# A change to a kernel

A Trainium2 kernel in raw Bass. Each change is traced through the code before it is run; then its result is given, and at the end why.

## The inputs

From the reference program:

~~~python
D_MODEL = 1024
BATCH = 1
SEQ = 512
DEPTH = 1
DEC_BATCH = 8
DEC_SEQ = 16
PAST_LEN = 128
CHUNK = 64
N_HEADS = 8
HEAD_DIM = 64
V_DIM = 2 * HEAD_DIM
QK_WIDTH = N_HEADS * 2 * HEAD_DIM
ATTN_WIDTH = N_HEADS * V_DIM
ATTN_SCALE = HEAD_DIM ** -0.5
Q_BLOCK = 128
C_CONV = D_MODEL
CONV_K = 31
SPLITS = [QK_WIDTH, 2 * QK_WIDTH, 2 * QK_WIDTH + ATTN_WIDTH, 2 * QK_WIDTH + ATTN_WIDTH + 2 * C_CONV]
W_IN_COLS = SPLITS[-1] + 2 * D_MODEL
PEER_HEADS = 8
N_KEYS = 128
N_EXPERTS = N_KEYS * N_KEYS
PEER_TOPK = 16
D_KEY = 256
D_KEY_HALF = D_KEY // 2
PEER_BLOCK = 128
EPS = 1e-6
NEG_INF = -1e30
kernel_name = "chunk_causal_diffattn_conformer_peer"
_drawn_inputs = setup_inputs
def setup_inputs(seed: int = 0) -> dict:
    key = jax.random.key(seed)
    ks = jax.random.split(key, 32)
    f32 = jnp.float32
    def nrm(k, shape, scale):
        return jax.random.normal(k, shape, f32) * scale
    L = DEPTH
    return {
        "x_prompt": nrm(ks[0], (BATCH, SEQ, D_MODEL), 1.0),
        "x_sample": nrm(ks[1], (DEC_BATCH, DEC_SEQ, D_MODEL), 1.0),
        "cache_k": nrm(ks[2], (L, DEC_BATCH, PAST_LEN, N_HEADS, 2, HEAD_DIM), 1.0),
        "cache_v": nrm(ks[3], (L, DEC_BATCH, PAST_LEN, N_HEADS, V_DIM), 1.0),
        "cache_conv": nrm(ks[4], (L, DEC_BATCH, CONV_K - 1, C_CONV), 1.0),
        "g_mix": 1.0 + nrm(ks[5], (L, D_MODEL), 0.02),
        "w_in": nrm(ks[6], (L, D_MODEL, W_IN_COLS), D_MODEL ** -0.5),
        "b_gate": nrm(ks[7], (L, 2 * D_MODEL), 0.01),
        "g_qn": 1.0 + nrm(ks[8], (L, HEAD_DIM), 0.02),
        "g_kn": 1.0 + nrm(ks[9], (L, HEAD_DIM), 0.02),
        "lam_q1": nrm(ks[10], (L, HEAD_DIM), 0.1),
        "lam_k1": nrm(ks[11], (L, HEAD_DIM), 0.1),
        "lam_q2": nrm(ks[12], (L, HEAD_DIM), 0.1),
        "lam_k2": nrm(ks[13], (L, HEAD_DIM), 0.1),
        "g_sub": 1.0 + nrm(ks[14], (L, V_DIM), 0.02),
        "w_attn_out": nrm(ks[15], (L, ATTN_WIDTH, D_MODEL), ATTN_WIDTH ** -0.5),
        "w_dw": nrm(ks[16], (L, CONV_K, 1, C_CONV), CONV_K ** -0.5),
        "b_dw": nrm(ks[17], (L, C_CONV), 0.01),
        "g_cln": 1.0 + nrm(ks[18], (L, C_CONV), 0.02),
        "b_cln": nrm(ks[19], (L, C_CONV), 0.01),
        "w_conv_out": nrm(ks[20], (L, C_CONV, D_MODEL), C_CONV ** -0.5),
        "w_out": nrm(ks[21], (L, D_MODEL, D_MODEL), D_MODEL ** -0.5),
        "g_ffn": 1.0 + nrm(ks[22], (L, D_MODEL), 0.02),
        "w_pq": nrm(ks[23], (L, D_MODEL, PEER_HEADS * D_KEY), D_MODEL ** -0.5),
        "sub_keys": nrm(ks[24], (L, PEER_HEADS, 2, N_KEYS, D_KEY_HALF), D_KEY_HALF ** -0.5),
        "expert_u": nrm(ks[25], (L, N_EXPERTS, D_MODEL), D_MODEL ** -0.5),
        "expert_v": nrm(ks[26], (L, N_EXPERTS, D_MODEL), PEER_HEADS ** -0.5),
    }
def setup_inputs(seed=0):
    import zlib
    import numpy as np
    out = dict(_drawn_inputs(seed))
    spreads = {}
    factors = {'b_gate': 6.527,
     'g_qn': 3.113,
     'lam_q1': 132.067,
     'g_sub': 37.352,
     'b_dw': 3.855,
     'g_cln': 43.871,
     'b_cln': 83.431,
     'lam_q2': 28.728,
     'g_ffn': 16.35,
     'lam_k2': 8.0}
    for name, (base, spread) in spreads.items():
        noise = np.random.default_rng([zlib.crc32(name.encode()), seed]).standard_normal(out[name].shape)
        drawn = base * np.exp(spread * noise) if base else spread * noise
        out[name] = __import__('jax').numpy.asarray(drawn.astype(out[name].dtype))
    for name, factor in factors.items():
        out[name] = (out[name] * factor).astype(out[name].dtype)
    return out
~~~

## The kernel

This version passes the check below. Parts that the changes do not touch are left out, as marked.

~~~python
import math
from contextlib import ExitStack
import concourse.bass as bass
from concourse import mybir
ALU = mybir.AluOpType
ACT = mybir.ActivationFunctionType
AX_X = mybir.AxisListType.X
F32 = mybir.dt.float32
U32 = mybir.dt.uint32
P = 128
D = 1024
DT = D // P
PROMPT = 512
TOK = 640
TILES = TOK // P
# ... lines 16 to 21 left out
TAPS = 31
HIST = TAPS - 1
# ... lines 24 to 27 left out
PH = 8
TOPK = 16
NKEYS = 128
T_OF = (256, 256, STREAMS * NEW)
# ... lines 32 to 40 left out
W_RING = 3
# ... lines 42 to 45 left out
GATHERS = TILES * PH * TOPK
PER_TILE = PH * TOPK
IDX_RING = 4
ROUTES = TILES * PH
C_GMIX, C_BGATE, C_BDW, C_GCLN, C_BCLN, C_GSUB, C_GQ, C_M, C_NM, C_EPS = 0, 8, 24, 32, 40, 48, 49, 51, 52, 53
C_I32, C_DW = 54, 86
COLS = C_DW + DT * TAPS
R_LAM, R_IOTA, R_GFFN = 0, 4 * DH, 4 * DH + TOPK
ROWS = R_GFFN
# ... lines 55 to 73 left out
class Chain:
    def __init__(self, eng, sem):
        self.eng, self.sem, self.n = eng, sem, 0
    def did(self, instruction):
        self.n += 1
        instruction.then_inc(self.sem, 1)
    def settled(self):
        self.eng.wait_ge(self.sem, self.n)
    def restart(self):
        self.settled()
        self.eng.sem_clear(self.sem)
# ... lines 85 to 91 left out
class Weave:
# ... lines 93 to 96 left out
    def go_on(self):
        pieces = 0
        while True:
            if self.route < self.scored and pieces < 2 and self.i >= TOPK * (self.route - 2) + 3 * self.piece - 3:
                self.search(self.route, self.piece)
                self.piece += 1
                pieces += 1
                if self.piece == PIECES:
                    self.route, self.piece = self.route + 1, 0
            elif self.i < min(int(self.due), TOPK * self.route):
                if self.i == PER_TILE * (self.held + 1):
                    self.held += 1
                    self.due = self.i - HOLD
# ... lines 110 to 116 left out
        self.go_on()
        self.due = min(self.due, self.i + 4.0)
    def close(self):
        while self.i < GATHERS:
# ... lines 121 to 127 stand in the diff
COST_ONORM = (1.5, 1.5, 1)
PIECES = 6
ATTEND_STEPS = (19, 19, 19)
class Front:
# ... lines 132 to 139 left out
def walk(do, gather, search, mark=None):
    weave = Weave(gather, search)
    pay = weave.pay
# ... lines 143 to 146 left out
    for g in range(GROUPS):
# ... lines 148 to 153 left out
        for s in range(12):
# ... lines 155 to 160 left out
            elif s < 9:
                do("qk_out", g, s - 1)
            else:
                do("values_out", g, s - 9)
# ... lines 165 to 170 stand in the diff
        do("values_out", g, 3)
        for s in range(ATTEND_STEPS[g]):
            if s < 2 * DT:
                do("diags", g, s // 2, s % 2)
# ... lines 175 to 179 left out
            elif s == 2 * DT:
                do("conv_end", g)
        if mark:
            mark(("attended", g), weave.i)
# ... lines 184 to 207 left out
        def scored(h):
            do("scores_out", g, h)
            weave.scored = PH * FIRST_TILE[g] + (h + 1 if h < PH - 1 else PH * NT[g])
# ... lines 211 to 227 left out
        if mark:
            mark(("routed", g), weave.i)
    weave.close()
    gather(GATHERS)
    gather(GATHERS + 1)
H_AT = 124
def item_of(i):
    tile, q = divmod(i, PER_TILE)
    return i + tile + (q >= H_AT)
def h_item(tile):
# ... lines 238 to 262 stand in the diff
            y_p, y_s, k_p, v_p, c_p, k_s, v_s, c_s):
    def sb(name, n):
        return ctx.enter_context(nc.sbuf_tensor(name, [P, n], F32))
    def sem(name):
        return ctx.enter_context(nc.semaphore(name))
    cols, rows_t, consts, lam, small = sb("cols", COLS), sb("rows", ROWS), sb("consts", 3 * P), sb("lam", 8), sb("small", 96)
    xn_r, qo_r, y_r = sb("xn", 2048), sb("qo", 2048), sb("y", 2048)
    u_r = sb("u", DT * U_T)
    kT_r, v_r = sb("kT", 4096), sb("v", 4096)
    w_r = sb("w", W_RING * 2048)
    uv_r, xs4 = sb("uv", FIRST_SLOTS * 2048), sb("xs4", 4 * D)
    res_r, idx_r = sb("res", IDX_RING * 16), sb("idx", IDX_RING * 16)
    wst_r = sb("wst", 2 * 128)
    work, srch = sb("work", 3072), sb("srch", 1200)
    sq_r, rz_r = sb("sq", 2 * 512), sb("rz", 2 * 512)
    psum = ctx.enter_context(nc.psum_tensor("psum", [P, 8, 512], F32))
    hx = nc.dram_tensor("hx", (TOK, 2 * D), F32).ap()
    scs = nc.dram_tensor("scs", (PH, P, TILES, 2 * NKEYS), F32).ap()
    ident, ones, halves = consts[:, 0:P], consts[:, P:2 * P], consts[:, 2 * P:3 * P]
    by_group = lambda r: [r[:, 0:DT * T].rearrange("p (c t) -> p c t", c=DT) for T in T_OF]
    by_tile = lambda r: [r[:, 0:n * D].rearrange("p (i n) -> p i n", i=n) for n in NT]
# ... lines 284 to 290 stand in the diff
    bd_r = u_r[:, 0:2048]
    bd = bd_r.rearrange("p (s r) -> p s r", s=STREAMS)
    v = v_r[:, :].rearrange("p (i n) -> p i n", i=4)
    v_s_r = y_r[:, 1024:2048]
    us_r = kT_r[:, 0:DT * STREAMS * U_S]
# ... lines 296 to 298 left out
    uv = [r[:, s * 2048:(s + 1) * 2048] for r, n in ((uv_r, FIRST_SLOTS), (v_r, 2), (kT_r, 2), (w_r, W_RING)) for s in range(n)]
    ck = [w_r[:, s * 2048:s * 2048 + 1024].rearrange("p (h t) -> p h t", h=HEADS) for s in range(W_RING)]
    cv = [w_r[:, s * 2048 + 1024:(s + 1) * 2048].rearrange("p (h e) -> p h e", h=HEADS) for s in range(W_RING)]
    xs = xs4[:, :].rearrange("p (j n) -> p j n", j=4)
    sq = [sq_r[:, s * 512:(s + 1) * 512] for s in range(2)]
    rz = [rz_r[:, s * 512:(s + 1) * 512] for s in range(2)]
    res = [res_r[:, 16 * n:16 * n + 16].rearrange("p (j c) -> p j c", j=4) for n in range(IDX_RING)]
    idx = [idx_r[:, 16 * n:16 * n + 16].bitcast(U32) for n in range(IDX_RING)]
    wst = [wst_r[:, s * 128:(s + 1) * 128].rearrange("p (j t) -> p j t", j=4) for s in range(2)]
# ... lines 308 to 326 left out
    gffn = work[:, 0:D]
# ... lines 328 to 335 left out
    a_act = [small[:, 72 + 4 * s:76 + 4 * s] for s in range(2)]
    w4 = small[:, 80:84]
    minus_lam, row_sign, gsub = lam[:, 4:5], lam[:, 5:6], lam[:, 7:8]
    col = lambda c: cols[:, c:c + 1]
    w_dw = cols[:, C_DW:C_DW + DT * TAPS].rearrange("p (c k) -> p c k", c=DT)
# ... lines 341 to 345 left out
    s_lg, s_T = [psum[:, b, 0:256] for b in (4, 5)], [psum[:, b, 0:256] for b in (2, 3)]
    s_o = psum[:, 7, 256:320]
    p_lg = lambda u: psum[:, 2 + u % 3, :]
# ... lines 349 to 355 stand in the diff
    k_stored, v_stored, c_stored, y_stored = [sem(n) for n in ("k_stored", "v_stored", "c_stored", "y_stored")]
    hx_stored = [sem(f"hx_stored{n}") for n in range(TILES)]
    bd_zero, hist_zero, bd_ready, lam_sum, lam_exp, lam_ready = [sem(n) for n in (
        "bd_zero", "hist_zero", "bd_ready", "lam_sum", "lam_exp", "lam_ready")]
    blk_ps, blk_act, blk_dve = sem("blk_ps"), sem("blk_act"), sem("blk_dve")
    sq_ready, sq_used, aux_ps, aux_read, root_ready, rz_used = [sem(n) for n in ("sq_ready", "sq_used", "aux_ps", "aux_read", "root_ready", "rz_used")]
    xn_ready, gate_ready, tap, tail_kept, diag_made, diag_used, conv_ps, conv_added = [sem(n) for n in (
        "xn_ready", "gate_ready", "tap", "tail_kept", "diag_made", "diag_used", "conv_ps", "conv_added")]
    s_ps, s_max, s_exp, s_prob, s_pT, s_pTs, s_out, s_done = [sem("s_" + n) for n in (
        "logits", "max_ready", "exp_ready", "probs", "probsT_ps", "probsT", "out_ps", "out_done")]
    p_ps, p_max, p_exp, p_prob, p_pT, p_pTs, p_out, p_done, p_masked = [sem("p_" + n) for n in (
        "logits", "max_ready", "exp_ready", "probs", "probsT_ps", "probsT", "out_ps", "out_done", "masked")]
    s_masked = sem("s_masked")
    o_ready, y_cent, y_norm, y_ready, m_ready = [sem(n) for n in ("o_ready", "y_cent", "y_norm", "y_ready", "m_ready")]
    r_sq, r_ln, r_std, x2_ready, x2T_ps, x2T_done = [sem(n) for n in ("r_sq", "r_ln", "r_std", "x2_ready", "x2T_ps", "x2T_done")]
    sc_ready, best_ready, exp_ready, ig_ready, sp_ps, sp_done, idx_ready = [sem(n) for n in (
        "sc_ready", "best_ready", "gate_exp", "ig_ready", "sp_ps", "sp_done", "idx_ready")]
    dots, acted, diag_ready, v_used, y_done = [sem(n) for n in ("dots", "acted", "diag_ready", "v_used", "y_done")]
    dve_did = sem("dve_did")
# ... lines 375 to 378 left out
    def _(sp):
        sp.dma_start(xn_r[:, 0:DT * T_OF[0]], xT[:, 0:DT * T_OF[0]]).then_inc(xT_in, 16)
        sp.dma_start(consts[:, :], consts_d).then_inc(consts_in, 16)
        sp.dma_start(cols[:, :], cols_d).then_inc(consts_in, 16)
        sp.dma_start(rows_t[:, :], rows_d[:, 0:ROWS]).then_inc(consts_in, 16)
# ... lines 384 to 391 left out
        for at in range(W_RING, LOADS):
            before, n = block_at(at - W_RING), block_at(at)
            if before is None:
                sp.wait_ge(s_out, 2 * (at - W_RING - FIRST_CACHE) + 2)
            else:
                sp.wait_ge(blk_ps, before + 1)
            if n is not None and n % BLOCKS == PQ + 2:
                sp.dma_start(u_r[:, 0:2048], keys_d).then_inc(keys_in, 16)
            load(at)
            if n is None:
                continue
            g, b = divmod(n, BLOCKS)
            if b == 2:
                o = DT * sum(T_OF[:g])
                sp.dma_start(xn_r[:, 0:DT * T_OF[g]], xT[:, o:o + DT * T_OF[g]]).then_inc(xT_in, 16)
            if b == 2 and g == LIVE:
                sp.wait_ge(p_ps, 64)
                sp.wait_ge(k_stored, 16)
                sp.dma_start(us_r, hist).then_inc(hist_in, 16)
            if b == OUT + 2:
                sp.dma_start(h_t[g], x[FIRST_ROW[g]:FIRST_ROW[g] + T_OF[g], :].rearrange("(i p) n -> p i n", p=P)).then_inc(x_in, 16)
                sp.dma_start(gffn, rows_d[:, R_GFFN:R_GFFN + D]).then_inc(gffn_in, 16)
    @block.gpsimd
    def _(pool):
        nc.gpsimd.memset(u[:, :, 0:HIST], 0.0).then_inc(hist_zero, 1)
        def free(m):
            b = BEFORE[m]
            if b is not None:
                tile, q = divmod(b, PER_TILE + 1)
                if q == H_AT:
                    pool.wait_ge(y_stored, 16 * (tile + 1))
                else:
                    pool.wait_ge(v_used, (PER_TILE * tile + q - (q > H_AT)) // 4 + 1)
            elif SLOT[m] >= FIRST_SLOTS + 4:
                pool.wait_ge(blk_ps, GROUPS * BLOCKS)
# ... lines 427 to 433 stand in the diff
            tile, q = divmod(i, PER_TILE)
            h, c = divmod(q, TOPK)
            kq, j = divmod(c, 4)
            if q == H_AT:
                m = h_item(tile)
                free(m)
                pool.wait_ge(hx_stored[tile], 32)
                pool.dma_start(uv[SLOT[m]][:, 0:D], hx[tile * P:(tile + 1) * P, 0:D]).then_inc(uv_landed[SLOT[m]], 16)
            k = PH * tile + h
            m = item_of(i)
# ... lines 444 to 446 left out
            nc.gpsimd.indirect_dma_start(out=uv[SLOT[m]], out_offset=None, in_=exp_uv,
                                         in_offset=bass.IndirectOffsetOnAxis(ap=idx[k % IDX_RING][:, 4 * j + kq:4 * j + kq + 1], axis=0)
                                         ).then_inc(uv_landed[SLOT[m]], 16)
# ... lines 450 to 454 left out
    def _(pe):
        front = Front()
        pe.wait_ge(consts_in, 48)
# ... lines 458 to 461 left out
        def by_channel(n, g, part, rows_of, first=False):
            T = T_OF[g]
            if part == 0:
                begin(n)
            for k in range(DT):
                if first and part == 0:
                    pe.wait_ge(xn_ready, DT * g + k + 1)
                last = nc.tensor.matmul(bank(n)[:, part * T:(part + 1) * T], wslot[position(n) % W_RING][:, k, part * P:(part + 1) * P],
                                        rows_of[:, k, :], start=(k == 0), stop=(k == DT - 1))
            if part == 1:
                last.then_inc(blk_ps, 1)
        def by_token(n, g, part, rows_of):
# ... lines 474 to 479 left out
            for t, k in steps:
                last = nc.tensor.matmul(bank(n)[:, t * 256:(t + 1) * 256], rows_of[:, k, t * P:(t + 1) * P], wslot[position(n) % W_RING][:, k, :],
                                        start=(k == 0), stop=(k == DT - 1))
            if part == 1:
                last.then_inc(blk_ps, 1)
# ... lines 485 to 489 left out
        def square_sum(a, s, n, weights):
            pe.wait_ge(sq_ready, s + 1)
            aux_free(a)
            nc.tensor.matmul(aux(a)[:, 0:n], weights, sq[s % 2][:, 0:n], start=True, stop=True).then_inc(aux_ps, 1)
        @front.part
        def norm(g):
# ... lines 496 to 499 left out
            for c in range(DT):
                pe.wait_ge(sq_ready, SQUARES * g + c + 1)
                last = nc.tensor.matmul(aux(a)[:, 0:T], ones, sq[c % 2][:, 0:T], start=(c == 0), stop=(c == DT - 1)).then_inc(sq_used, 1)
# ... lines 503 to 517 left out
        def values(g, i, part):
            by_token(block_number(g, V + i), g, part, xn[g])
        in_7 = {"spreads": 0, "heads": 0, "streams": 0}
        def spread_read():
            pe.wait_ge(sp_done, in_7["spreads"])
# ... lines 523 to 526 left out
        def attend_streams(k):
            def logits(n):
# ... lines 529 to 539 left out
                for k in range(4):
# ... lines 541 to 543 left out
                    last = nc.tensor.matmul(s_lg[n % 2][32 * k:32 * k + 32, P:2 * P], lhsT, kT_s[:, h, :], start=True, stop=True)
                last.then_inc(s_ps, 1)
# ... lines 546 to 551 left out
            def weighted(n):
# ... lines 553 to 557 left out
                for k in range(4):
# ... lines 559 to 561 left out
                    last = nc.tensor.matmul(out, v_s_r[:, h * P:(h + 1) * P], sT[n % 2][:, 1, k, :], start=False, stop=True)
                last.then_inc(s_out, 1)
# ... lines 564 to 570 left out
        def attend_prompt(g, k):
# ... lines 572 to 586 left out
            def turn(n):
# ... lines 588 to 590 left out
                for c in range(2 * g + n % 2 + 1):
                    last = nc.tensor.transpose(p_T[:, c * P:(c + 1) * P], probs[n % 2][:, 0, c * P:(c + 1) * P], ident)
                last.then_inc(p_pT, 1)
            def weighted(n):
# ... lines 595 to 600 left out
                for c in range(tiles):
                    last = nc.tensor.matmul(p_o[:, t * P:(t + 1) * P], v[:, c, h * P:(h + 1) * P], diffT[n % 2][:, c * P:(c + 1) * P],
                                            start=(c == 0), stop=(c == tiles - 1))
                last.then_inc(p_out, 1)
# ... lines 605 to 618 left out
        def lnsum(g):
# ... lines 620 to 626 left out
            for j in range(DT):
                last = nc.tensor.matmul(aux(a)[:, 0:T_OF[g]], ones, y[g][:, j, :], start=(j == 0), stop=(j == DT - 1))
            last.then_inc(aux_ps, 1)
# ... lines 630 to 661 left out
        def rows(g):
            for t in range(NT[g]):
# ... lines 664 to 668 left out
                for k in range(DT):
                    last = nc.tensor.transpose(psum[:, 5 + k // 4, (k % 4) * P:(k % 4 + 1) * P], x2[g][:, t, k * P:(k + 1) * P], ident)
                last.then_inc(x2T_ps, 1)
# ... lines 672 to 677 left out
        def scores(g, h):
            a = AUX * g + RZ + h
            T = T_OF[g]
# ... lines 681 to 683 left out
            for t in range(NT[g]):
                for part in range(2):
                    last = nc.tensor.matmul(aux(a)[:, t * 256 + part * P:t * 256 + (part + 1) * P], qs[h % 2][:, part * T + t * P:part * T + (t + 1) * P],
                                            keys[:, h, part * P:(part + 1) * P], start=True, stop=True)
            last.then_inc(aux_ps, 1)
        def search(n, piece):
# ... lines 690 to 696 left out
            for j in range(4):
                for a in range(4):
                    last = nc.tensor.matmul(spread_ps[32 * a:32 * a + 32, j, :, :], ident[:, 32 * j:32 * j + 32], by_rank[:, a, :, :],
                                            start=True, stop=True)
            last.then_inc(sp_ps, 1)
        def gather(i):
# ... lines 703 to 705 left out
            pe.wait_ge(diag_ready, k + 1)
            if k % 32 == 0 and k > 0:
                pe.wait_ge(y_done, k // 32)
            for s in range(2):
                for j in range(4):
                    last = nc.tensor.matmul(psum[32 * j:32 * j + 32, s, :], wst[k % 2][:, j, :], uv[SLOT[item_of(4 * k + j)]][:, D + s * 512:D + (s + 1) * 512],
                                            start=(k % 32 == 0), stop=(k % 32 == 31))
            last.then_inc(v_used, 1)
        @front.part
        def conv(g, j, part):
            T, M = T_OF[g], chunks(g)
            if j == 0 and part == 0:
                if g == LIVE:
                    pe.wait_ge(hist_in, 16)
                elif g == 0:
# ... lines 721 to 734 left out
    def _(act):
        front = Front()
        act.wait_ge(lam_sum, 1)
        nc.scalar.activation(lam[:, 2:4], lam[:, 0:2], ACT.Exp).then_inc(lam_exp, 1)
        table = [None]
        def exp_and_log():
            if table[0] != "natural_log_exp_and_others":
# ... lines 742 to 748 stand in the diff
                if r < 8:
                    act.wait_ge(sq_used, 16 * before + r + 1)
                elif r < 16:
                    act.wait_ge(aux_ps, AUX * before + 2 + r - 8)
                elif r < 24:
                    act.wait_ge(aux_ps, AUX * before + 11 + r - 16)
                else:
                    act.wait_ge(sq_used, 16 * before + 8 + r - 24 + 1)
# ... lines 757 to 766 stand in the diff
        @front.part
        def norm(g):
            act.wait_ge(xT_in, 16 * (g + 1))
            for c in range(DT):
                square(SQUARES * g + c, xn[g][:, c, :], T_OF[g])
            root(g, 0, T_OF[g], 1.0 / D)
        @front.part
# ... lines 774 to 783 stand in the diff
            n = block_number(g, QK + i)
            T = T_OF[g]
            act.wait_ge(blk_ps, n + 1)
# ... lines 787 to 790 left out
            if i == 0 and g >= 1:
                for tile in range(FIRST_TILE[g]):
                    act.wait_ge(hx_stored[tile], 32)
            if i < 4:
                dst = q_o[g][:, h:h + 2, :]
            elif g == LIVE:
# ... lines 797 to 803 left out
        @front.part
        def values_out(g, i):
            n = block_number(g, V + i)
# ... lines 807 to 812 stand in the diff
            else:
                nc.scalar.activation(v[:, first:first + 2, i * 256:(i + 1) * 256], bank(n)[:, 0:512].rearrange("p (i n) -> p i n", i=2),
                                     ACT.Copy).then_inc(blk_act, 1)
# ... lines 816 to 818 left out
            if i == 3 and g == 1:
                act.wait_ge(head_ready, 8 * (g + 1))
                act.dma_start(k_p, kT_r[:, :]).then_inc(k_stored, 16)
# ... lines 822 to 830 left out
            if i == 2 and g == LIVE:
                act.wait_ge(bd_zero, 1)
                act.wait_ge(head_ready, 8 * g + 4)
                for m in range(2):
                    part = slice(m * DH, (m + 1) * DH)
                    nc.scalar.activation(bd_r.rearrange("p (s h m q) -> p s h m q", s=STREAMS, h=HEADS, m=2)[part, :, :, m, :],
# ... lines 837 to 846 stand in the diff
                s, half = divmod(n, 2)
                act.wait_ge(s_out, n + 1)
                if n == 0:
                    act.wait_ge(bd_ready, 2)
                nc.scalar.activation(q_o[LIVE][:, 4 * half:4 * half + 4, NEW * s:NEW * (s + 1)], s_o.rearrange("p (h q) -> p h q", h=4),
                                     ACT.Copy).then_inc(s_done, 1)
        def attend_prompt(g, k):
# ... lines 854 to 863 stand in the diff
            if 2 <= k < 18:
                c = k - 2
                n = (2 * g + c % 2 + 1) * P
# ... lines 867 to 884 left out
        def lnsum(g):
# ... lines 886 to 889 left out
            nc.scalar.activation(rz[r % 2][:, 0:T], aux(a)[:, 0:T], ACT.Copy, scale=1.0 / D).then_inc(aux_read, 1)
# ... lines 891 to 902 left out
        def lnsq(g):
            T = T_OF[g]
            for j in range(DT):
                act.wait_ge(y_cent, DT * g + j + 1)
# ... lines 907 to 923 stand in the diff
        def rows(g):
            act.wait_ge(blk_dve, emptied(block_number(g, OUT + 3)))
            for t in range(NT[g]):
# ... lines 927 to 933 left out
                exp_and_log()
                nc.scalar.activation(hstd, ss, ACT.Ln, scale=1.0 / D, bias=eps).then_inc(r_ln, 1)
                act.wait_ge(r_ln, n + 1)
                nc.scalar.activation(rstd, hstd, ACT.Exp, scale=-0.5).then_inc(r_std, 1)
                act.dma_start(hx[n * P:(n + 1) * P, 0:D], h_t[g][:, t, :]).then_inc(hx_stored[n], 16)
                act.wait_ge(x2_ready, n + 1)
                act.dma_start(hx[n * P:(n + 1) * P, D:2 * D], x2[g][:, t, :]).then_inc(hx_stored[n], 16)
                act.wait_ge(x2T_ps, n + 1)
# ... lines 942 to 947 stand in the diff
            T = T_OF[g]
            act.wait_ge(blk_ps, n + 1)
            if h >= 2:
# ... lines 951 to 964 left out
        def search(n, piece):
            tile, h = divmod(n, PH)
            if piece == 0:
                stored = 8 * (tile // 2) + h
                act.wait_ge(sc_stored[stored % 2], 16 * (stored // 2 + 1))
                if n >= 2:
# ... lines 971 to 994 stand in the diff
        @front.part
        def diags(g, j, part):
            if j == 0 and part == 0:
# ... lines 998 to 1007 left out
        def conv(g, j, part):
            if j == DT - 1 and part == TAP_PARTS - 1 and g == 1:
                act.wait_ge(blk_dve, emptied(block_number(g, GLU + 7)))
                act.dma_start(c_p.rearrange("p (c t) -> p c t", c=DT), u[:, :, 256:256 + HIST]).then_inc(c_stored, 16)
        walk(front, gather, search)
    @block.vector
    def _(dve):
        front = Front()
        steps = Chain(dve, dve_did)
        did, settled = steps.did, steps.settled
        dve.wait_ge(consts_in, 48)
        for k in range(2):
            did(nc.vector.tensor_tensor(lam_tmp[:, k * DH:(k + 1) * DH], rows_t[:, 2 * k * DH:(2 * k + 1) * DH],
                                        rows_t[:, (2 * k + 1) * DH:(2 * k + 2) * DH], ALU.mult))
        did(nc.vector.tensor_scalar(gsub, col(C_GSUB), 1.0 - LAMBDA_INIT, None, ALU.mult))
        settled()
# ... lines 1024 to 1034 left out
        def norm(g):
            T = T_OF[g]
# ... lines 1037 to 1041 left out
            for c in range(DT):
                last = nc.vector.scalar_tensor_tensor(xn[g][:, c, :], xn[g][:, c, :], col(C_GMIX + c), r[:, 0:T], ALU.mult, ALU.mult)
                last.then_inc(xn_ready, 1)
# ... lines 1045 to 1047 left out
        def glu_out(g, j):
            n = block_number(g, GLU + j)
            T = T_OF[g]
            if j == 0 and g == LIVE:
                dve.wait_ge(hist_in, 16)
# ... lines 1053 to 1057 left out
            if g == LIVE:
                nc.vector.tensor_tensor(u_s[:, j, :, HIST:], bank(n)[:, 0:T].rearrange("p (s t) -> p s t", s=STREAMS),
                                        sq[j % 2][:, 0:T].rearrange("p (s t) -> p s t", s=STREAMS), ALU.mult).then_inc(blk_dve, 1)
            else:
                nc.vector.tensor_tensor(u[:, j, HIST:], bank(n)[:, 0:T], sq[j % 2][:, 0:T], ALU.mult).then_inc(blk_dve, 1)
        @front.part
        def heads(g, i):
            T = T_OF[g]
# ... lines 1066 to 1073 left out
            nc.vector.tensor_tensor(dst, dst, r, ALU.mult).then_inc(head_ready, 1)
# ... lines 1075 to 1084 left out
        def conv(g, j, part):
            T = T_OF[g]
# ... lines 1087 to 1092 left out
            for k in range(DVE_TAPS[g] * part // TAP_PARTS, DVE_TAPS[g] * (part + 1) // TAP_PARTS):
                src = u_s[:, j, :, k:k + NEW] if g == LIVE else u[:, j, k:k + T]
                w = w_dw[:, j, k:k + 1]
                if k == 0:
                    nc.vector.tensor_scalar(dst, src, w, col(C_BDW + j), ALU.mult, ALU.add).then_inc(tap, 1)
                else:
                    dve.wait_ge(tap, taps_before(g) + DVE_TAPS[g] * j + k)
                    nc.vector.scalar_tensor_tensor(dst, src, w, dst, ALU.mult, ALU.add).then_inc(tap, 1)
            if j == DT - 1 and part == TAP_PARTS - 1 and g == 0:
                nc.vector.tensor_copy(tails, u[:, :, 256:256 + HIST]).then_inc(tail_kept, 1)
        def attend_streams(k):
# ... lines 1104 to 1110 left out
            if 1 <= k <= 16:
# ... lines 1112 to 1117 left out
                nc.vector.tensor_scalar(sp_probs[n % 4], sp_probs[n % 4], s_rden[n % 2][:, 1:2], None, ALU.mult).then_inc(s_prob, 1)
            if k < 16:
# ... lines 1120 to 1130 left out
                nc.vector.tensor_scalar(s_nmx[k % 2], s_mx[k % 2], -SCALE, None, ALU.mult).then_inc(s_max, 1)
        def attend_prompt(g, k):
            base = 16 * g
            if 1 <= k <= 16:
# ... lines 1135 to 1141 left out
                nc.vector.scalar_tensor_tensor(probs[c % 2][:, 0, 0:n], probs[c % 2][:, 0, 0:n], rden[c % 2][:, 0:1], probs[c % 2][:, 1, 0:n],
                                               ALU.mult, ALU.add).then_inc(p_prob, 1)
            if k < 16:
# ... lines 1145 to 1154 left out
                nc.vector.tensor_scalar(nmx[k % 2], mx[k % 2], -SCALE, None, ALU.mult).then_inc(p_max, 1)
# ... lines 1156 to 1173 left out
        def onorm(g, h):
            if h >= 1:
                n = HEADS * g + h
                r = root(g, 9 + h)
                nc.vector.scalar_tensor_tensor(q_o[g][:, h - 1, :], q_o[g][:, h - 1, :], gsub, r[:, 0:T_OF[g]], ALU.mult, ALU.mult).then_inc(o_ready, 1)
# ... lines 1179 to 1181 left out
        def lnsq(g):
            T = T_OF[g]
            r = root(g, 18)
            for j in range(DT):
                nc.vector.tensor_tensor(y[g][:, j, :], y[g][:, j, :], r[:, 0:T], ALU.mult).then_inc(y_norm, 1)
# ... lines 1187 to 1190 left out
        def merge_out(g, j):
            n = block_number(g, MERGE + 2 * j + 1)
            T = T_OF[g]
# ... lines 1194 to 1200 left out
            nc.vector.tensor_tensor(both[:, 0:2 * T], bank(n)[:, 0:2 * T], sq[j % 2][:, 0:2 * T], ALU.mult).then_inc(blk_dve, 1)
# ... lines 1202 to 1204 left out
        def out_out(g, i):
            n = block_number(g, OUT + i)
            if i == 0:
                dve.wait_ge(x_in, 16 * (g + 1))
# ... lines 1209 to 1214 left out
        def rows(g):
            for t in range(NT[g]):
# ... lines 1217 to 1219 left out
                nc.vector.scalar_tensor_tensor(x2[g][:, t, :], h_t[g][:, t, :], rstd, gffn, ALU.mult, ALU.mult).then_inc(x2_ready, 1)
        def search(n, piece):
# ... lines 1222 to 1243 left out
            elif piece == 3:
# ... lines 1245 to 1247 left out
                did(nc.vector.tensor_scalar(nb, bs[:, 0:1], -1.0, None, ALU.mult))
                settled()
                nc.vector.max(bs[:, 8:16], cand2).then_inc(best_ready, 1)
                dve.wait_ge(best_ready, n + 1)
                did(nc.vector.max_index(bj[:, 8:16], bs[:, 8:16], cand2))
            elif piece == 4:
                settled()
                did(nc.vector.tensor_scalar(ab[0], bj, 4, None, ALU.logical_shift_right))
                did(nc.vector.tensor_scalar(ab[1], bj, TOPK - 1, None, ALU.bitwise_and))
                settled()
                for k in range(2):
                    did(nc.vector.tensor_tensor(eq[k], ab[k][:, :, None].to_broadcast([P, TOPK, TOPK]),
                                                iota16[:, None, :].to_broadcast([P, TOPK, TOPK]), ALU.is_equal))
                settled()
                for k in range(2):
                    did(nc.vector.tensor_tensor(eq[k], eq[k], ti[:, k:k + 1, :].to_broadcast([P, TOPK, TOPK]), ALU.mult))
                settled()
                for k in range(2):
                    did(nc.vector.tensor_reduce(ij[k], eq[k], AX_X, ALU.add))
                dve.wait_ge(exp_ready, n + 1)
                did(nc.vector.reciprocal(er, esum))
                settled()
                if n >= 4:
                    dve.wait_ge(sp_ps, n - 3)
                did(nc.vector.tensor_scalar(ig[n % 4][:, 16:32], ex, er, None, ALU.mult))
                did(nc.vector.scalar_tensor_tensor(ig[n % 4][:, 0:16], ij[0], float(NKEYS), ij[1], ALU.mult, ALU.add))
                settled()
                dve.sem_inc(ig_ready, 1)
            elif piece == 5:
# ... lines 1277 to 1295 stand in the diff
                dve.wait_ge(uv_landed[SLOT[m]], landed_in_slot(m))
                both = uv[SLOT[m]][:, 0:D].rearrange("p (s n) -> p s n", s=2)
# ... lines 1298 to 1312 stand in the diff
        encoder(nc, ctx, *args)
def lay_out(inp):
    import numpy as np
    c = np.ascontiguousarray
    f = np.float32
    x = np.concatenate([inp["x_prompt"].reshape(PROMPT, D), inp["x_sample"].reshape(STREAMS * NEW, D)])
# ... lines 1319 to 1322 left out
    cols = np.concatenate([by_column(inp[n][0]) for n in ("g_mix", "b_gate", "b_dw", "g_cln", "b_cln", "g_sub")]
# ... lines 1324 to 1330 left out
    pairs = [(cut(w_in, 3 * D + j * P, P), cut(w_in, 4 * D + j * P, P)) for j in range(DT)]
    pairs += [(cut(w_in, i * 256, P), cut(w_in, i * 256 + P, P)) for i in range(12)]
    for j in range(DT):
        pairs += [(cut(w_in, 5 * D + j * P, P), cut(w_in, 6 * D + j * P, P)), (cut(w_ao, j * P, P), cut(w_co, j * P, P))]
# ... lines 1335 to 1369 left out
~~~

## The check

Each version is built for the chip and then run in the instruction-level simulator with its race detector on. The run must end, and the outputs must be finite and agree with the reference within bounds. A version can fail by a data race, a semaphore race, a deadlock, NaN or inf, wrong values, a read of memory that it has not written, or a refusal by the build. The simulator fills memory that was never written with NaN and refuses most reads of bytes that still belong to an earlier tile.

## Change 1, to the kernel above

~~~diff
--- before.py
+++ after.py
@@ -121,7 +121,7 @@
             self.due = self.i + 1
             self.go_on()
 GATHERS_PER_US = 0.40
-HOLD = 5
+HOLD = 3
 COST_GLU = (7, 7, 5)
 COST_CONV = (5, 5, 4)
 COST_ATTEND = (5, 6, 6)
@@ -165,6 +165,8 @@
             if s < 8:
                 block("qk", g, s, COST_GLU[g])
             else:
+                if mark and s == 8:
+                    mark(("values", g), weave.i)
                 block("values", g, s - 8, COST_GLU[g])
             if 2 <= s < 10:
                 do("sums", g, s - 2)
@@ -238,25 +240,33 @@
     return (PER_TILE + 1) * tile + H_AT
 ITEMS = GATHERS + TILES
 FIRST_SLOTS = 9
+EARLY = FIRST_SLOTS + 1
+def quad_of(m):
+    tile, q = divmod(m, PER_TILE + 1)
+    return (PER_TILE * tile + q - (q > H_AT)) // 4
 def slot_plan():
     marks = {}
     skip = lambda *_: None
     walk(skip, skip, skip, mark=lambda name, i: marks.__setitem__(name, i))
     grown = [(item_of(marks["attended", 1] + 9), 2), (item_of(marks["attended", LIVE] + 12), 2), (item_of(marks["routed", LIVE] + 12), 3)]
-    last = {s: None for s in range(FIRST_SLOTS)}
+    last = {s: None for s in (*range(FIRST_SLOTS), EARLY)}
+    end = item_of(marks["values", 1] - 9)
     released = lambda m: m if m % (PER_TILE + 1) != H_AT else m + 16
     slots, before = [], []
     for m in range(ITEMS):
+        if m == end:
+            early = last.pop(EARLY)
         while grown and m >= grown[0][0]:
             for _ in range(grown.pop(0)[1]):
                 last[len(last)] = None
-        new = [s for s in last if last[s] is None]
-        s = new[0] if new else min(last, key=lambda k: released(last[k]))
+        open_to = [s for s in last if m >= end or s != EARLY or m % (PER_TILE + 1) != H_AT]
+        new = [s for s in open_to if last[s] is None]
+        s = new[0] if new else min(open_to, key=lambda k: released(last[k]))
         slots.append(s)
         before.append(last[s])
         last[s] = m
-    return slots, before, len(last)
-SLOT, BEFORE, SLOTS = slot_plan()
+    return slots, before, len(last), early
+SLOT, BEFORE, SLOTS, EARLY_LAST = slot_plan()
 def landed_in_slot(m):
     return 16 * sum(SLOT[k] == SLOT[m] for k in range(m + 1))
 def encoder(nc, ctx, x, xT, wts, keys_d, cols_d, rows_d, consts_d, caches, hist, exp_uv,
@@ -284,7 +294,7 @@
     xn, q_o, y = by_group(xn_r), by_group(qo_r), by_group(y_r)
     h_t, x2 = by_tile(y_r), by_tile(qo_r)
     u = u_r[:, :].rearrange("p (c t) -> p c t", c=DT)
-    tails = v_r[:, 2048:2048 + DT * HIST].rearrange("p (c t) -> p c t", c=DT)
+    tails = kT_r[:, 256:256 + DT * HIST].rearrange("p (c t) -> p c t", c=DT)
     kT = kT_r[:, :].rearrange("p (h t) -> p h t", h=HEADS)
     kT_s = xn_r[:, 1024:2048].rearrange("p (h t) -> p h t", h=HEADS)
     m_of = [u_r[:, 0:2048].rearrange("p (c t) -> p c t", c=DT)] * 2 + [qo_r[:, 1024:2048].rearrange("p (c t) -> p c t", c=DT)]
@@ -349,7 +359,8 @@
     p_T, p_o = psum[:, 5, :], psum[:, 7, 256:512]
     spread_ps = psum[:, 7, 0:32].rearrange("p (j k c) -> p j k c", j=4, k=2)
     keys_in, gffn_in, head_ready = sem("keys_in"), sem("gffn_in"), sem("head_ready")
-    consts_in, hist_in, xT_in, x_in, xs_in = [sem(n) for n in ("consts_in", "hist_in", "xT_in", "x_in", "xs_in")]
+    consts_in, hist_in, xT_in, x_in = [sem(n) for n in ("consts_in", "hist_in", "xT_in", "x_in")]
+    xs_in = [sem(f"xs_in{j}") for j in range(4)]
     sc_stored, sc_landed = [[sem(f"{n}{s}") for s in range(2)] for n in ("sc_stored", "sc_landed")]
     w_landed = [sem(f"w_landed{s}") for s in range(W_RING)]
     uv_landed = [sem(f"uv_landed{s}") for s in range(SLOTS)]
@@ -427,7 +438,7 @@
             elif SLOT[m] >= FIRST_SLOTS + 2:
                 pool.wait_ge(conv_added, GROUPS * DT)
                 pool.wait_ge(c_stored, 32)
-            elif SLOT[m] >= FIRST_SLOTS:
+            elif SLOT[m] >= FIRST_SLOTS and m > EARLY_LAST:
                 pool.wait_ge(p_out, 32)
                 pool.wait_ge(v_stored, 32)
         for i in range(GATHERS):
@@ -742,7 +753,9 @@
                 table[0] = "natural_log_exp_and_others"
                 nc.scalar.preload_act_table_set(table[0])
         def own_table(name):
-            table[0] = name
+            if table[0] != name:
+                table[0] = name
+                nc.scalar.preload_act_table_set(name)
         def square(s, src, n):
             if s >= 2:
                 before, r = divmod(s - 2, SQUARES)
@@ -757,10 +770,10 @@
             nc.scalar.activation(sq[s % 2][:, 0:n], src, ACT.Square).then_inc(sq_ready, 1)
         def root(g, i, n, scale):
             a, r = AUX * g + i, RZ * g + i
+            exp_and_log()
             act.wait_ge(aux_ps, a + 1)
             if r >= 2:
                 act.wait_ge(rz_used, r - 1)
-            exp_and_log()
             nc.scalar.activation(rz[r % 2][:, 0:n], aux(a)[:, 0:n], ACT.Ln, scale=scale, bias=eps).then_inc(aux_read, 1)
             act.wait_ge(aux_read, a + 1)
             nc.scalar.activation(rz[r % 2][:, 0:n], rz[r % 2][:, 0:n], ACT.Exp, scale=-0.5).then_inc(root_ready, 1)
@@ -774,10 +787,10 @@
         def glu_out(g, j):
             n = block_number(g, GLU + j)
             T = T_OF[g]
+            own_table("sigmoid_and_others")
             act.wait_ge(blk_ps, n + 1)
             if j >= 2:
                 act.wait_ge(blk_dve, emptied(n - 2))
-            own_table("sigmoid")
             nc.scalar.activation(sq[j % 2][:, 0:T], bank(n)[:, T:2 * T], ACT.Sigmoid).then_inc(gate_ready, 1)
         @front.part
         def qk_out(g, i):
@@ -807,6 +820,8 @@
             first = 2 * g
             if i == 0 and g == LIVE:
                 act.wait_ge(hx_stored[3], 32)
+            if i == 0 and g == 1:
+                act.wait_ge(v_used, quad_of(EARLY_LAST) + 1)
             act.wait_ge(blk_ps, n + 1)
             if g == LIVE:
                 nc.scalar.activation(v_s_r[:, i * 256:(i + 1) * 256], bank(n)[:, 0:256], ACT.Copy).then_inc(blk_act, 1)
@@ -837,10 +852,10 @@
                                          q_o[g].rearrange("p h (s q) -> p s h q", s=STREAMS)[part], ACT.Copy).then_inc(bd_ready, 1)
         def attend_streams(k):
             if k < 16:
+                exp_and_log()
                 act.wait_ge(s_max, k + 1)
                 if k >= 4:
                     act.wait_ge(s_pT, k - 3)
-                exp_and_log()
                 nc.scalar.activation(sp_probs[k % 4], s_lg[k % 2], ACT.Exp, bias=s_nmx[k % 2], scale=SCALE, accum_out=s_den[k % 2]).then_inc(s_exp, 1)
             if k >= 3 and k < 19:
                 n = k - 3
@@ -854,10 +869,10 @@
             base = 16 * g
             if k < 16:
                 n = (2 * g + k % 2 + 1) * P
+                exp_and_log()
                 act.wait_ge(p_max, base + k + 1)
                 if k >= 2:
                     act.wait_ge(p_pT, base + k - 1)
-                exp_and_log()
                 for j in range(2):
                     nc.scalar.activation(probs[k % 2][:, j, 0:n], p_lg(2 * (base + k) + j)[:, 0:n], ACT.Exp,
                                          bias=nmx[k % 2][:, j:j + 1], scale=SCALE, accum_out=den[k % 2][:, j:j + 1]).then_inc(p_exp, 1)
@@ -907,17 +922,17 @@
                 square(SQUARES * g + 24 + j, y[g][:, j, :], T)
             root(g, 18, T, 1.0 / D)
             for j in range(DT):
+                own_table("silu_and_others")
                 act.wait_ge(y_norm, DT * g + j + 1)
-                own_table("silu")
                 nc.scalar.activation(y[g][:, j, :], y[g][:, j, :], ACT.Silu, bias=col(C_BCLN + j), scale=col(C_GCLN + j)).then_inc(y_ready, 1)
         @front.part
         def gates_out(g, j):
             n = block_number(g, MERGE + 2 * j)
             T = T_OF[g]
+            own_table("sigmoid_and_others")
             act.wait_ge(blk_ps, n + 1)
             if j >= 2:
                 act.wait_ge(blk_dve, emptied(n - 3))
-            own_table("sigmoid")
             nc.scalar.activation(sq[j % 2][:, 0:T], bank(n)[:, 0:T], ACT.Sigmoid, bias=col(C_BGATE + j))
             nc.scalar.activation(sq[j % 2][:, T:2 * T], bank(n)[:, T:2 * T], ACT.Sigmoid, bias=col(C_BGATE + DT + j)).then_inc(blk_act, 1)
         @front.part
@@ -942,6 +957,7 @@
                 for c in range(2):
                     last = nc.scalar.activation(xn[g][:, 4 * c:4 * c + 4, t * P:(t + 1) * P], psum[:, 5 + c, :].rearrange("p (c t) -> p c t", c=4), ACT.Copy)
                 last.then_inc(x2T_done, 1)
+                stored[0] += 1
         @front.part
         def query_out(g, h):
             n = block_number(g, PQ + h)
@@ -971,24 +987,32 @@
                     act.wait_ge(best_ready, n - 1)
                 act.dma_start(sc[n % 2].rearrange("p m k -> p (m k)"), scs[h, :, tile, :]).then_inc(sc_landed[n % 2], 16)
             elif piece == 3:
+                exp_and_log()
                 act.wait_ge(best_ready, n + 1)
-                exp_and_log()
                 nc.scalar.activation(ex, bs, ACT.Exp, bias=nb, accum_out=esum).then_inc(exp_ready, 1)
+        stored, loaded = [0], [0]
+        def reload(pieces):
+            while loaded[0] < pieces:
+                tile, j = divmod(loaded[0], 4)
+                act.wait_ge(hx_stored[tile], 32)
+                if tile >= 1:
+                    act.wait_ge(dots, PER_TILE * (tile - 1) + H_AT + j + 1)
+                for a in range(4):
+                    act.dma_start(xs[32 * a:32 * a + 32, j, :], hx[tile * P + 32 * j:tile * P + 32 * j + 32, D:2 * D]).then_inc(xs_in[j], 16)
+                loaded[0] += 1
         def gather(i):
             tile, q = divmod(i, PER_TILE)
             if i % 4 == 0 and i > 0:
                 k = i // 4 - 1
+                own_table("gelu_apprx_tanh_and_others")
                 act.wait_ge(dots, 4 * k + 4)
                 if k >= 2:
                     act.wait_ge(diag_ready, k - 1)
-                own_table("gelu")
                 nc.scalar.activation(a_act[k % 2], a_dot[k % 2], ACT.Gelu_apprx_tanh).then_inc(acted, 1)
+            if q > H_AT and tile + 1 < stored[0]:
+                reload(4 * (tile + 1) + q - H_AT)
             if q == 0 and tile < TILES:
-                act.wait_ge(hx_stored[tile], 32)
-                if tile >= 1:
-                    act.wait_ge(dots, PER_TILE * tile)
-                for a in range(4):
-                    act.dma_start(xs[32 * a:32 * a + 32, :, :], hx[tile * P:(tile + 1) * P, D:2 * D].rearrange("(j t) n -> t j n", j=4)).then_inc(xs_in, 16)
+                reload(4 * (tile + 1))
             if (q == 7 and tile >= 1) or i == GATHERS + 1:
                 act.wait_ge(y_done, tile)
                 act.dma_start(y_s if tile == TILES else y_p[(tile - 1) * P:tile * P, :], uv[SLOT[h_item(tile - 1)]][:, 0:D]).then_inc(y_stored, 16)
@@ -1277,19 +1301,18 @@
                 dve.wait_ge(sp_ps, n + 1)
                 nc.vector.tensor_copy(res[n % IDX_RING], spread_ps[:, :, 1, :]).then_inc(sp_done, 1)
                 nc.vector.tensor_copy(idx[n % IDX_RING].rearrange("p (j c) -> p j c", j=4), spread_ps[:, :, 0, :]).then_inc(idx_ready, 1)
+        def weights(k):
+            n = k // 4
+            dve.wait_ge(acted, k + 1)
+            dve.wait_ge(sp_done, n + 1)
+            did(nc.vector.tensor_tensor(w4, a_act[k % 2], res[n % IDX_RING][:, :, k % 4], ALU.mult))
+            settled()
+            if k >= 2:
+                dve.wait_ge(v_used, k - 1)
+            nc.vector.tensor_tensor(wst[k % 2], cols[:, None, C_I32:C_I32 + 32].to_broadcast([P, 4, 32]), w4[:, :, None].to_broadcast([P, 4, 32]),
+                                    ALU.mult).then_inc(diag_ready, 1)
         def gather(i):
             tile, q = divmod(i, PER_TILE)
-            if i % 4 == 0 and i > 0:
-                k = i // 4 - 1
-                n = k // 4
-                dve.wait_ge(acted, k + 1)
-                dve.wait_ge(sp_done, n + 1)
-                did(nc.vector.tensor_tensor(w4, a_act[k % 2], res[n % IDX_RING][:, :, k % 4], ALU.mult))
-                settled()
-                if k >= 2:
-                    dve.wait_ge(v_used, k - 1)
-                nc.vector.tensor_tensor(wst[k % 2], cols[:, None, C_I32:C_I32 + 32].to_broadcast([P, 4, 32]), w4[:, :, None].to_broadcast([P, 4, 32]),
-                                        ALU.mult).then_inc(diag_ready, 1)
             if (q == 5 and tile >= 1) or i == GATHERS + 1:
                 m = h_item(tile - 1)
                 dve.wait_ge(v_used, 32 * tile)
@@ -1298,15 +1321,17 @@
                 nc.vector.tensor_tensor(both, both, acc, ALU.add).then_inc(y_done, 1)
             if i >= GATHERS:
                 return
-            if q == 0:
-                dve.wait_ge(xs_in, 64 * (tile + 1))
             k, j = divmod(i, 4)
+            if q < 4:
+                dve.wait_ge(xs_in[j], 64 * (tile + 1))
             if k >= 2 and j == 0:
                 dve.wait_ge(acted, k - 1)
             m = item_of(i)
             dve.wait_ge(uv_landed[SLOT[m]], landed_in_slot(m))
             row = uv[SLOT[m]][:, 0:D]
             nc.vector.tensor_tensor_reduce(row, row, xs[:, j, :], 1.0, 0.0, ALU.mult, ALU.add, a_dot[k % 2][:, j:j + 1]).then_inc(dots, 1)
+            if j == 0 and k >= 1:
+                weights(k - 1)
         walk(front, gather, search)
 def program(nc, *args):
     with ExitStack() as ctx:
~~~

### Trace

1. The hunks in order.
 - `HOLD` 5 to 3 changes the interleaving of gathers in `Weave`.
 - `mark(("values", g), weave.i)` is added to `walk`.
 - `slot_plan` gains `EARLY = FIRST_SLOTS + 1 = 10` and `quad_of`. Slot 10 is `v_r[:, 2048:4096]`, open until `end`.
 - `tails` moves from `v_r[:, 2048:]` to `kT_r[:, 256:496]`.
 - `xs_in` becomes four semaphores.
 - Pool's `free` skips the `p_out`/`v_stored` waits for items up to `EARLY_LAST`.
 - `own_table` now issues a preload, and table calls move ahead of waits in `root`, `glu_out`, `attend_*`, `lnsq`, `gates_out`, `search` and `gather`.
 - `values_out(1, 0)` on ACT waits for `v_used >= quad_of(EARLY_LAST) + 1`.
 - `rows` on ACT counts `stored[0]`, and `reload` loads `xs` by quarter.
 - On DVE, weight building moves into `weights(k)`, called after the dot product. The `xs_in` wait is per `j`.

2. `HOLD` and the mark. PE, ACT, DVE and `slot_plan` use the same `walk`, so the order of gathers is the same for all of them. The mark is taken only when `mark` is passed. `HOLD` also shifts `weave.i` at the marks, and `slot_plan` takes `end` from the new mark, so the slots can change as well as the timing.

3. The slot plan. Before `end`, `last` holds 0..8 and 10. At `m == end`, `last.pop(EARLY)` leaves nine keys, so `last[len(last)]` later adds 9, then 10. This needs `end` to precede the first growth. It does, since the values mark of group 1 comes before `marks["attended", 1] + 9`. H items avoid slot 10 through `open_to`, so `EARLY_LAST` names an expert item and `quad_of` gives its quad.

4. Does ACT's write of `v` for group 1 hit an early slot still in use? The slot's last reader is the PE matmul over `uv[SLOT[...]][:, D + ...]`, which increments `v_used`. DVE's dot on the first half precedes it through `dots`, `acted` and `diag_ready`. `act.wait_ge(v_used, quad_of(EARLY_LAST) + 1)` covers both halves. Could that wait stall for ever? The early item has a gather index of at most mark - 10, so its quad k has 4k + 4 at most mark - 6. The ACT and DVE steps for it are therefore earlier in program order. PE's exact trip is decided in lines 703 to 705, which are left out.

5. Later use of slot 10. `BEFORE` is None again after regrowth, and `m > EARLY_LAST` then holds, so `p_out >= 32` and `v_stored >= 32` are awaited. This place is ordered.

6. `tails` at `kT_r[:, 256:496]` is head 0, positions 256 to 495 of `kT`. Group 0 keys take positions 0 to 255 of each head, so the copy lands on free columns. Group 1 writes head 0's upper half at `qk_out(1, 4)`, after eight GLU blocks. The read of `tails` falls in left-out DVE lines; nothing printed shows it later than group 1's GLU.

7. `reload`, first trip: tile 0, pieces 0 to 3 at q = 0. Each j gets four DMAs of 16 on `xs_in[j]`, which is 64, and DVE waits `xs_in[j] >= 64 * (tile + 1)` for q < 4. Rows `tile * P + 32 * j` onward go to `xs[32a:32a+32, j, :]`, the same mapping as the old rearrange. Middle trip: at tile 1, q = 125, `reload(8 + 1)` loads tile 2, j = 0, after `dots >= 128 + 124 + 1 = 253`. Gather 252 is q = 124 with j = 0, the last use of `xs[:, 0, :]` by tile 1, and it is earlier in DVE's order. The next increments of `xs_in[0]` thus follow the earlier DVE wait, so no count mixes. The `stored` list is bound before `walk` runs.

8. Table preloads. `own_table` sets `table[0]` and preloads once per change. The Trainium skill names `sigmoid_and_others` and a separate gelu-tanh set; it does not name `silu_and_others`. Each table call that moved still has a wait between it and its activation, so data order is unchanged.

9. The DVE gather. The old code ran, at `i % 4 == 0 and i > 0`, `k = i // 4 - 1`, before `if i >= GATHERS: return`. GATHERS = 5 * 8 * 16 = 640, so at i = 640 it handled k = 159. In the new code `if j == 0 and k >= 1: weights(k - 1)` stands after that return. First trips: i = 0 gives none; i = 4, k = 1, calls `weights(0)`; i = 8 calls `weights(1)`. Middle: i = 320 calls `weights(79)`. Last: i = 636, k = 159, calls `weights(158)`; i = 637 to 639 have j of 1 to 3 and call nothing. At i = 640 q = 0 and tile = 5, so the accumulation branch is skipped and the return is taken. At i = 641 = `GATHERS + 1` the accumulation branch runs, then the return.

10. Is `weights(159)` called elsewhere? The two DVE hunks and the two printed lines between them make up the whole gather function; `walk(front, gather, search)` follows and ends the engine's program. No other call exists. `diag_ready` is incremented only in `weights`, so it ends at 159.

11. Who needs the 160th? PE's `pe.wait_ge(diag_ready, k + 1)` at k = 159 needs 160, and `stop=(k % 32 == 31)` shows that quad closes tile 4's sum. Even without lines 703 to 705, DVE at i = 641 executes `dve.wait_ge(v_used, 32 * tile)` with tile = 5, which is `v_used >= 160`. PE cannot supply that while blocked at `diag_ready >= 160`. DVE holds no further instruction that could raise it. ACT's `act.wait_ge(y_done, 5)` then also stalls.

12. Does the later weight position stall earlier trips? With at least eight usable slots, gather i reuses the slot of about i - 8. The quad of that item has `weights` at a DVE trip of at most i - 4, so the ring keeps moving until the end.

13. Weighing. The slot, `tails` and `xs` changes close on the printed waits, apart from the left-out lines named. The lost `weights(159)` is certain on every schedule: the last quad's diagonal is never made, and PE, DVE and ACT should stop waiting on one another at the tail. A hang is the forecast.

Verdict before the run: it deadlocks (chance of passing: 3 in 100).

### Result

The version deadlocked.

~~~text
DeadlockException: Deadlock detected!
simulate(): machine quiescent with 37 timeline(s) still parked — deadlock:
  Core 0: PE is stuck at I-10348 (Matmult, kernel.py:722): diag_ready (Sem204) is 159 and must be >= 160. Everything found on this core that adds to it has run; DVE I-20030 (TensorTensor, kernel.py:1312) is the last in program order.
  Core 0: SP is stuck at I-20052 (EventSemaphore, just after kernel.py:400): barrier_Pool_Activation_PE_DVE_SP_release (Sem97) is 0 and must be >= 1. PL I-20055 (EventSemaphore) would add 4, but com
~~~

## Trying a fix

Steps 9 to 11 of the trace found this fault. PE's wait for `diag_ready` to be at least 160 is the trip k = 159; the message's 159 is what `weights(0)` to `weights(158)` supply, since the return at `i >= GATHERS` skips `weights(159)`. The SP line is cut short.

~~~diff
--- before.py
+++ after.py
@@ -1320,4 +1320,6 @@
                 both = uv[SLOT[m]][:, 0:D].rearrange("p (s n) -> p s n", s=2)
                 nc.vector.tensor_tensor(both, both, acc, ALU.add).then_inc(y_done, 1)
+            if i == GATHERS:
+                weights(GATHERS // 4 - 1)
             if i >= GATHERS:
                 return
~~~

At i = 640 DVE makes the 160th diagonal before its wait for `v_used` of 160 at i = 641. All 640 dots are issued earlier, and ACT's last gelu at its own i = 640 needs only 158 diagonals, so no new circle forms. Each quad is built exactly once. The remaining risk is a race or wrong value that the hang hid, in the early slot, the moved `tails` or the quarter loads of `xs`, where some lines are left out. Chance of passing: 85 in 100.

The patched version passed the check.

The run confirms that the 160th `diag_ready` increment was all that kept the tail from ending; the patched version was not run on a chip. The patch cures the fault by building the missing last diagonal, and adds no wait to any earlier trip. It gives up no part of the change. The early slot, the moved `tails` and the quarter loads of `xs` passed together with it, but no run tested any of them alone.

## Why change 1 failed

The rule comes from the code and the message: a wait needs increments that bring its semaphore to the value it names. Before the change the weight block stood ahead of the early return, so the first drain trip still served the last quad. A chip would hang too: the debugging page of the Trainium skill lists unsatisfiable semaphore waits as a cause of hangs. Not run on a chip.

The trace in hindsight. The forecast of the hang was right, by the right cause. Steps 9 to 11 decided it.

Step 12 holds. `range(FIRST_SLOTS)` gives nine slots and slot 10 makes ten before `end`; from `end` until the first growth there are nine. An H item occupies one at a time, which leaves at least eight. The call `weights(k - 1)` for items 4(k-1) to 4k - 1 runs at trip 4k, so item i - 8 is served at trip i - 4 when i is a multiple of 4 and earlier otherwise; for i = 4k + 1 that trip is i - 5.

Steps 5 and 6 lean on left-out lines in part, as does the PE trip in step 4. The pass of the patched version supports those closures, though it tested none of them alone.

To carry over. When a per-group action in a pipelined loop moves from before an early return to after it, count its runs through the drain trips and compare the total with the last value that a consumer waits for.
